# A change to a kernel

A Trainium2 kernel in Tile. Each change is traced through the code before it is run; then its result is given, and at the end why.

## The inputs

From the reference program:

~~~python
D_MODEL = 1024
BATCH = 1
SEQ = 1024
DEPTH = 2
CTX_LEN = 256
GRID_W = 64
HEAD_DIM = 64
DN_HEADS = 4
GA_HEADS = 4
GA_KV_HEADS = 2
WA_HEADS = 4
WA_KV_HEADS = 2
FT_GROUPS = 4
FT_GROUP_DIM = 64
D_MIX = (DN_HEADS + GA_HEADS + WA_HEADS) * HEAD_DIM + FT_GROUPS * FT_GROUP_DIM
DN_DIM = DN_HEADS * HEAD_DIM
DN_COLS = 4 * DN_DIM + 4 * DN_HEADS
GA_COLS = (GA_HEADS + 2 * GA_KV_HEADS) * HEAD_DIM
WA_COLS = (WA_HEADS + 2 * WA_KV_HEADS) * HEAD_DIM
FT_COLS = FT_GROUPS * FT_GROUP_DIM
IN_COLS = DN_COLS + GA_COLS + WA_COLS + FT_COLS
CONV_W = 3
DN_CHUNK = 64
Q_BLOCK = 128
WINDOW = 128
ROPE_THETA = 10000.0
FFN_HIDDEN = 256 * math.ceil(8 * D_MODEL / (3 * 256))
N_MOD = 6
EPS = 1e-6
NEG_INF = -1e30
kernel_name = 'hybrid_dit_deltanet_gqa_window_fourier'
_drawn_inputs = setup_inputs
def setup_inputs(seed: int = 0) -> dict:
    key = jax.random.key(seed)
    ks = jax.random.split(key, 22)
    f32 = jnp.float32
    def normal(k, shape, scale):
        return jax.random.normal(k, shape, f32) * scale
    def gain(k, shape):
        return 1.0 + 0.02 * jax.random.normal(k, shape, f32)
    dt = jnp.exp(jax.random.uniform(ks[11], (DEPTH, 2, DN_HEADS), f32, math.log(1e-3), math.log(1e-1)))
    return {
        'x': normal(ks[0], (BATCH, SEQ, D_MODEL), 1.0),
        'c': normal(ks[1], (BATCH, D_MODEL), 1.0),
        'ctx': normal(ks[2], (BATCH, CTX_LEN, D_MODEL), 1.0),
        'c_ctx': normal(ks[3], (D_MODEL,), 1.0),
        'norm1_g': gain(ks[4], (DEPTH, D_MODEL)),
        'norm2_g': gain(ks[5], (DEPTH, D_MODEL)),
        'w_ada': normal(ks[6], (DEPTH, D_MODEL, N_MOD * D_MODEL), 0.5 * D_MODEL ** -0.5),
        'b_ada': normal(ks[7], (DEPTH, N_MOD * D_MODEL), 0.01),
        'w_in': normal(ks[8], (DEPTH, D_MODEL, IN_COLS), D_MODEL ** -0.5),
        'dn_conv_w': normal(ks[9], (DEPTH, CONV_W, 3 * DN_DIM), CONV_W ** -0.5),
        'dn_A_log': jnp.log(jax.random.uniform(ks[10], (DEPTH, 2, DN_HEADS), f32, 1.0, 16.0)),
        'dn_dt_bias': dt + jnp.log(-jnp.expm1(-dt)),
        'dn_norm_g': gain(ks[12], (DEPTH, HEAD_DIM)),
        'ga_q_norm': gain(ks[13], (DEPTH, HEAD_DIM)),
        'ga_k_norm': gain(ks[14], (DEPTH, HEAD_DIM)),
        'wa_q_norm': gain(ks[15], (DEPTH, HEAD_DIM)),
        'wa_k_norm': gain(ks[16], (DEPTH, HEAD_DIM)),
        'wa_sink': normal(ks[17], (DEPTH, WA_HEADS), 0.5),
        'w_out': normal(ks[18], (DEPTH, D_MIX, D_MODEL), D_MIX ** -0.5),
        'w_ffn_gate': normal(ks[19], (DEPTH, D_MODEL, FFN_HIDDEN), D_MODEL ** -0.5),
        'w_ffn_up': normal(ks[20], (DEPTH, D_MODEL, FFN_HIDDEN), D_MODEL ** -0.5),
        'w_ffn_down': normal(ks[21], (DEPTH, FFN_HIDDEN, D_MODEL), FFN_HIDDEN ** -0.5),
    }
def setup_inputs(seed=0):
    import zlib
    import numpy as np
    out = dict(_drawn_inputs(seed))
    spreads = {}
    factors = {'ctx': 3.663,
     'norm1_g': 8.0,
     'norm2_g': 6.386,
     'b_ada': 3.875,
     'dn_norm_g': 8.0,
     'ga_q_norm': 8.0,
     'ga_k_norm': 8.0,
     'wa_q_norm': 8.0,
     'wa_k_norm': 8.0,
     'wa_sink': 8.0}
    for name, (base, spread) in spreads.items():
        noise = np.random.default_rng([zlib.crc32(name.encode()), seed]).standard_normal(out[name].shape)
        drawn = base * np.exp(spread * noise) if base else spread * noise
        out[name] = jnp.asarray(drawn.astype(out[name].dtype))
    for name, factor in factors.items():
        out[name] = (out[name] * factor).astype(out[name].dtype)
    return out
~~~

## The kernel

This version passes the check below. Parts that the changes do not touch are left out, as marked.

~~~python
import math
from contextlib import ExitStack
from itertools import chain, cycle
import numpy as np
import concourse.bass as bass
import concourse.tile as tile
from concourse import mybir
F32 = mybir.dt.float32
F32R = mybir.dt.float32r
BF16 = mybir.dt.bfloat16
AF = mybir.ActivationFunctionType
ALU = mybir.AluOpType
AX = mybir.AxisListType
PSUM = bass.MemoryType.PSUM
DRAM = bass.MemoryType.DRAM
D = 1024
SEQ = 1024
CTX = 256
L = 2
HID = 2816
NHID = HID // 128
EPS = 1e-6
NB = (512, 512, 256)
CT = 2
PN1, PN2, PBA, PCV, PDG, PDT, PAL, PSK, NPAR = 0, 8, 16, 64, 82, 83, 91, 99, 103
# ... lines 26 to 32 stand in the diff
        self.tc, self.nc, self.ins, self.out = tc, tc.nc, ins, out
        self.dbg = dbg or {}
        nc = tc.nc
        self.V, self.A, self.G, self.T, self.S = nc.vector, nc.scalar, nc.gpsimd, nc.tensor, nc.sync
        self.pool = ctx.enter_context(tc.tile_pool(name="sb", bufs=1))
        self.pp = ctx.enter_context(tc.tile_pool(name="ps", bufs=1, space=PSUM))
        self.dp = ctx.enter_context(tc.tile_pool(name="dr", bufs=1, space=DRAM))
        self.n = 0
        self.bufs = dict(CFG)
        self.group = None
        self.table, self.marker, self.since = None, None, []
    def nm(self, s):
        self.n += 1
        return f"{s}_{self.n}"
# ... lines 47 to 49 left out
    def t(self, tag, shape, dt=F32, bufs=None):
        return self.pool.tile(shape, dt, name=self.nm(tag), tag=tag, bufs=bufs or self.bufs.get(tag, 2))
    def u8(self, dt=F32, name="u8"):
        return self.t("u8", [128, 2048], dt)
    def s2(self, dt=F32):
        return self.t("s2", [128, 512], dt)
    def u4(self, dt=F32):
        return self.t("u4", [128, 1024], dt)
    def z4(self, dt=F32):
        return self.t("z4", [128, 1024], dt)
    def k1(self, dt=F32):
        return self.t("k1", [128, 256], dt)
    def w(self, dt=F32):
        return self.t("w", [128, 1088], dt)
# ... lines 64 to 66 left out
    def ps(self):
        return self.pp.tile([128, 512], F32, name=self.nm("b1"), tag="b1", bufs=4)
    def d1(self):
        return self.pp.tile([128, 512], F32, name=self.nm("d1"), tag="d1", bufs=2)
    def d2(self):
        return self.pp.tile([128, 2, 512], F32, name=self.nm("d2"), tag="d2", bufs=1)
# ... lines 73 to 76 left out
    def act(self, out, in_, f, **kw):
        s = TABLES.get(f)
        if s is None:
            return self.A.activation(out, in_, f, **kw)
        if s != self.table:
            m = self.A.preload_act_table_set(s)
            for o in self.since:
                self.after(m, o)
            self.table, self.marker, self.since = s, m, []
        i = self.A.activation(out, in_, f, **kw)
        self.after(i, self.marker)
        self.since.append(i)
        return i
    def after(self, i, o):
        self.tc.add_manual_dep(i.ins, o.ins.name, mybir.DependencyInfo(
            mybir.DependencyClass.NoSync, mybir.DependencyReason.DATA), reason="table set")
    def inorder(self, group):
        if self.group:
            self.after(group[0], self.group[-1])
        self.group = group
    def tt(self, out, a, b, op, eng=None):
        return (eng or self.V).tensor_tensor(out=out, in0=a, in1=b, op=op)
    def stt(self, out, a, s, b, o0, o1):
        return self.V.scalar_tensor_tensor(out=out, in0=a, scalar=s, in1=b, op0=o0, op1=o1)
    def mm(self, out, l, r, start=True, stop=True):
        return self.T.matmul(out, l, r, start=start, stop=stop)
    def split(self, src, hi, lo, lo_eng=None):
        self.A.copy(hi, src)
        self.tt(lo, src, hi.bitcast(F32), ALU.subtract, lo_eng)
    def wload(self, src, n, lo_eng=None):
        raw, hi, lo = self.w(), self.w(F32R), self.w(F32R)
        self.last = self.S.dma_start(out=raw[:, :n], in_=src)
        self.split(raw[:, :n], hi[:, :n], lo[:, :n], lo_eng or self.G)
        return hi, lo
    def consts(self):
        i = self.ins
        self.cst = self.one([128, NCST])
        self.S.dma_start(out=self.cst[:, :CRP], in_=i["cst"][:, :CRP])
        self.bcst = self.one([128, NBCST], BF16)
        self.S.dma_start(out=self.bcst, in_=i["bcst"])
# ... lines 117 to 119 left out
        self.blk = c[:, CBK:CBK + 128]
# ... lines 121 to 144 left out
        self.S.dma_start(out=cc, in_=i["cc"])
        self.cs = self.one([128, 8, 32])
# ... lines 147 to 149 left out
        for r in range(2):
            self.S.dma_start(out=self.cd[r].rearrange("(k p) -> p k", p=128), in_=self.cs[:, :, r])
# ... lines 152 to 155 left out
        for l in range(L):
# ... lines 157 to 159 left out
            self.nea.append(n)
        self.sk8, self.nsk8 = [], []
        for l in range(L):
            n = self.one([128, 4])
            self.V.tensor_scalar(out=n, in0=self.par[l][:, PSK:PSK + 4], scalar1=8.0, scalar2=None, op0=ALU.mult)
            self.sk8.append(n)
            n = self.one([128, 4])
            self.V.tensor_scalar(out=n, in0=self.sk8[-1], scalar1=-1.0, scalar2=None, op0=ALU.mult)
            self.nsk8.append(n)
        self.mod = [self.one([128, 2, 6, 8]) for _ in range(L)]
        self.mod2 = self.one([128, 2, 6, 8])
        self.am = [self.one([128, 2, 2, 8]) for _ in range(L)]
    def ada(self, l, md):
        ps = self.ps()
        src = self.ins["wada"][l]
        for k in range(8):
            raw = self.w()
            self.last = self.S.dma_start(out=raw[:, :1024], in_=src[k * 128:(k + 1) * 128, md * 1024:(md + 1) * 1024])
            for g in range(4):
                self.mm(ps[32 * g:32 * g + 32, :256], self.cs[:, k, :], raw[:, g * 256:(g + 1) * 256], k == 0, k == 7)
            yield
        m4 = self.k1()
        self.A.copy(m4, ps[:, :256])
# ... lines 183 to 191 left out
        yield
    def scales(self, l, md):
        if md in (1, 4):
            w = 0 if md == 1 else 1
            pn = self.par[l][:, (PN1, PN2)[w]:(PN1, PN2)[w] + 8]
            for r in range(2):
                self.stt(self.am[l][:, r, w, :], self.mod[l][:, r, md, :], 1.0, pn, ALU.add, ALU.mult)
    def ada_v(self, l, mds, raws):
        dump = self.t("k1", [128, 512], BF16)
        cb = [s.rearrange("p a b c -> p (a b c)") for s in self.st]
        for kh in range(2):
            for r in range(2):
                d = self.S.dma_start(out=cb[r], in_=self.cd[r:r + 1, kh * 512:kh * 512 + 512].broadcast_to([128, 512]))
                self.after(d, self.last)
            acc = (self.mod[l], self.mod2)[kh]
            for md in mds:
                for j in range(4):
                    raw = raws()
                    d = self.S.dma_start(out=raw, in_=self.ins["wadt"][l, md, kh, j])
                    self.after(d, self.last)
                    for m in range(2):
                        x = raw[:, 512 * m:512 * m + 512]
                        for r in range(2):
                            self.V.scalar_tensor_tensor(out=x if r else dump[:, :512], in0=x, scalar=1.0, in1=cb[r], op0=ALU.mult, op1=ALU.mult,
                                                        accum_out=acc[:, r, md, 2 * j + m:2 * j + m + 1])
                    yield
                if kh:
                    ba = self.par[l][:, PBA + md * 8:PBA + md * 8 + 8].unsqueeze(1).broadcast_to([128, 2, 8])
                    mod = self.mod[l][:, :, md, :]
                    self.tt(mod, mod, self.mod2[:, :, md, :], ALU.add)
                    self.tt(mod, mod, ba, ALU.add)
                    self.scales(l, md)
    def act_tiles(self, blk, dt=F32, tags=None):
        n = NB[blk]
# ... lines 226 to 233 stand in the diff
            if after:
                self.after(d, after)
        return x
    def norm(self, x, blk, l, which, h, late=False):
        n, r = NB[blk], int(blk == CT)
        ps = None
        for k in range(8):
            sq = self.s2()[:, :n]
            self.act(sq, x[k], AF.Square)
            if k if late else k % 2:
                self.tt(ss, ss, sq, ALU.add, self.V if which else self.G)
            else:
                ss = sq
            if k == 7 or (not late and k % 2):
                if ps is None:
                    ps = self.d1()[:, :n]
                self.mm(ps, self.ones, ss, late or k == 1, k == 7)
            yield
        sh = self.mod[l][:, r, 3 * which, :]
        am = self.am[l][:, r, which, :]
        rs = self.s2()[:, :n]
        self.act(rs, ps, AF.Ln, scale=1.0 / D, bias=self.eps)
        self.act(rs, rs, AF.Exp, scale=-0.5)
        if which and blk != CT:
            yield from self.operands_norm(x, blk, am, sh, rs, h)
            return
        th = tl = None
        if blk == 1:
            th, tl = {0: "y4", 1: "y4", 2: "y4"}, {0: "o4", 1: "o4"}
        hi = self.act_tiles(blk, F32R, th)[0]
        if which:
            t = self.u8(F32R).rearrange("p (k n) -> p k n", n=n)
            lo = [t[:, k] for k in range(8)]
        else:
            lo = self.act_tiles(blk, F32R, tl)[0]
        h[blk] = hi, lo
        for k in range(8):
            t = self.s2()[:, :n]
            self.stt(t, x[k], am[:, k:k + 1], rs, ALU.mult, ALU.mult)
            self.act(hi[k], t, AF.Identity, bias=sh[:, k:k + 1])
            self.stt(lo[k], t, sh[:, k:k + 1], hi[k].bitcast(F32), ALU.add, ALU.subtract)
# ... lines 275 to 298 stand in the diff
        ks = list(ks)
        out = []
        for j, k in enumerate(ks):
            a, b = first and j == 0, last and j == len(ks) - 1
            out.append(self.mm(ps, wh(k), xh(k), a, False))
            out.append(self.mm(ps, wh(k), xl(k), False, False))
            out.append(self.mm(ps, wl(k), xh(k), False, b))
        return out
    def wk(self, w, cols=128):
        return tuple((lambda k, v=t[:, :8 * cols].rearrange("p (k c) -> p k c", c=cols): v[:, k, :]) for t in w)
    def part(self, src, tile, eng=None):
        n = math.prod(src.shape[1:])
        hl = tile[:, :n], tile[:, n:2 * n]
        self.split(src, *((t.rearrange("p (c f) -> p c f", f=src.shape[2]) if len(src.shape) == 3 else t) for t in hl), eng)
        return hl
    def left(self, a, ct=False):
        (a11, a12), (a21, a22) = a
        n = math.prod(a11.shape[1:])
        eng = iter(LOS * 2)
        def add(x, y, op):
            t = self.s2()[:, :n]
            if len(x.shape) == 3:
                t = t.rearrange("p (c f) -> p c f", f=x.shape[2])
            self.tt(t, x, y, op, self.G)
# ... lines 323 to 405 stand in the diff
            for u in range(2):
                raws = [self.w()[:, :1024] for _ in range(2)]
                for e, raw in enumerate(raws):
# ... lines 409 to 415 stand in the diff
                        self.act(s, c, AF.Silu)
                    else:
                        self.tt(s, s, c, ALU.mult, self.G if j else self.V)
                for e, s in enumerate(sc):
                    if u == 0:
                        self.act(s, two[:, e, :256], AF.Silu)
                    else:
                        self.tt(s, s, two[:, e, :256], ALU.mult)
                        self.S.dma_start(out=hdc[p, :, 256 * e:256 * e + 256], in_=s)
                if 2 * p + u > 0:
                    for _ in range(3):
                        next(side, None)
            self.S.dma_start(out=hd[p], in_=sg)
        for _ in side:
            pass
# ... lines 431 to 473 stand in the diff
        for b in blks:
            ps = self.ps()[:, :NB[b]]
            self.fm(ps, w, (lambda k: h[b][0][k], lambda k: h[b][1][k]))
            evict(b, ps)
    def proj_tm(self, l, g, blks, h, evict, ab=(), bg=None):
        cols = 272 if g == 0 else 256
        src = self.ins["wt0"][l] if g == 0 else self.ins["wt"][l, g - 1]
        ws = [self.wload(src[kh], 4 * cols, self.V if CT in blks and kh else self.G) for kh in range(2)]
        ws = [[t[:, :4 * cols].rearrange("p (k c) -> p k c", c=cols) for t in w] for w in ws]
        for b in blks:
            n = 16 if b in ab else cols
            for j in range(NB[b] // 128):
                ps = self.ps()[:, :n]
                sl = slice(j * 128, (j + 1) * 128)
                for k in range(8):
                    wh, wl = ws[k // 4][0][:, k % 4, :n], ws[k // 4][1][:, k % 4, :n]
                    xh, xl = h[b][0][k][:, sl], h[b][1][k][:, sl]
                    self.mm(ps, xh, wh, k == 0, False)
                    self.mm(ps, xh, wl, False, False)
                    self.mm(ps, xl, wh, False, k == 7)
# ... lines 494 to 496 left out
    def dn_new(self, lat, l, with_o):
        s = Seq()
        s.lat, s.l, s.with_o = lat, l, with_o
        s.T, s.blks = (8, (0, 1)) if lat else (2, (CT,))
        s.ab = self.t("ab", [128, 8, 16])
        if lat:
            kq = {(a, b): self.u4().rearrange("p (j n) -> p j n", j=2) for b in range(2) for a in range(2)}
            vt = {b: self.u4().rearrange("p (a n) -> p a n", a=2) for b in range(2)}
            s.kqb = lambda a, b: kq[a, b]
            s.vtb = lambda a, b: vt[b][:, a, :]
        else:
            kq = self.u4().rearrange("p (a j n) -> p a j n", a=2, j=2)
            vv = self.u4()
            vt = vv[:, :512].rearrange("p (a n) -> p a n", a=2)
            s.o4 = [vv[:, 512:].rearrange("p (t c) -> p t c", c=256)]
            S = self.u4().rearrange("p (d s i) -> p d s i", d=2, i=64)
# ... lines 513 to 516 left out
        s.dr = [self.dram([128, 2, 768]) for _ in range(s.T)]
# ... lines 518 to 520 left out
    def blocks(self):
        for d in range(2):
            for q in range(4):
                yield d, q, slice(32 * q, 32 * q + 32), slice(32 * (q % 2), 32 * (q % 2) + 32)
    def dn_conv(self, s, m, b, ps):
        n, a = NB[b], m % 2
        dst = s.vtb(a, b) if m < 2 else s.kqb(a, b)[:, 1 if m < 4 else 0, :]
        w = self.par[s.l][:, PCV + 3 * m:PCV + 3 * m + 3]
        self.act(dst, ps, AF.Copy, scale=w[:, 1:2])
        self.stt(dst[:, 1:n], ps[:, 0:n - 1], w[:, 0:1], dst[:, 1:n], ALU.mult, ALU.add)
        self.stt(dst[:, 0:n - 1], ps[:, 1:n], w[:, 2:3], dst[:, 0:n - 1], ALU.mult, ALU.add)
        if b == 0:
            e = self.t("edge", [128, 1], bufs=4)
            self.V.tensor_copy(e, ps[:, n - 1:n])
            s.edge[m] = (e, dst)
            return
        if b == 1:
            e, d0 = s.edge.pop(m)
            self.stt(dst[:, 0:1], e, w[:, 0:1], dst[:, 0:1], ALU.mult, ALU.add)
            self.stt(d0[:, 511:512], ps[:, 0:1], w[:, 2:3], d0[:, 511:512], ALU.mult, ALU.add)
            self.act(d0, d0, AF.Silu)
        self.act(dst, dst, AF.Silu)
    def dn_l2(self, s, a, j, b):
        n = NB[b]
        x = s.kqb(a, b)[:, j, :]
        z = self.z4()
        sq, rs = z[:, :n], z[:, 512:512 + n]
        self.tt(sq, x, x, ALU.mult, self.G)
        ps = self.d1()[:, :n]
        self.mm(ps, self.blk, sq)
        self.act(rs, ps, AF.Ln, bias=self.eps)
        self.act(rs, rs, AF.Exp, scale=-0.5, bias=self.ln8 if j == 1 else 0.0)
        self.tt(x, x, rs, ALU.mult)
    def dn_gates(self, s):
        T, par = s.T, self.par[s.l]
# ... lines 556 to 561 left out
        self.V.tensor_scalar(out=u[:, :, 8:16], in0=ab[:, :, 8:16], scalar1=-1.0, scalar2=None, op0=ALU.mult)
# ... lines 563 to 567 left out
        G = sm("g_g")
        self.tt(G, u[:, :, 0:8], bc(self.nea[s.l]), ALU.mult)
        ps = self.d1()
# ... lines 571 to 573 left out
        s.G, s.BC, s.KD = G, sm("g_bc"), sm("g_kd")
# ... lines 575 to 578 left out
        for d in range(2):
            hs = slice(4 * d, 4 * d + 4)
# ... lines 581 to 588 left out
        for c in range(2):
            ph = self.d1()[:, :T * 8]
            hc = slice(64 * c, 64 * c + 64)
# ... lines 592 to 603 left out
        ps = self.d1()
# ... lines 605 to 610 left out
    def dn_gram(self, s, t, dc):
# ... lines 612 to 614 left out
        for c in range(2):
            cs = slice(64 * c, 64 * c + 64)
# ... lines 617 to 622 left out
        for a in range(2):
            cs = slice(256 + a * 128, 384 + a * 128)
# ... lines 625 to 639 left out
        self.S.dma_start(out=s.dr[t][:, :, 0:n], in_=ki[:, :, 0:n])
        self.S.dma_start(out=s.dr[t][:, :, 512:], in_=v.unsqueeze(1).broadcast_to([128, 2, 256]))
    def dn_solve(self, s):
        ns = 4 * s.T
        V = self.V
# ... lines 645 to 652 left out
        for j in range(1, 31):
            n = 31 - j
            for d in range(2):
                z, eng = zs[d].rearrange("p (r i) -> p r i", i=32), (V, V if s.lat else self.G)[d]
# ... lines 657 to 706 left out
    def dn_scan(self, s):
# ... lines 708 to 710 left out
        T, nj = s.T, 2 if s.with_o else 1
        if s.lat:
            s.o4 = [self.t("o4", [128, 1024]).rearrange("p (t c) -> p t c", c=256) for _ in range(2)]
        slot = lambda j: s.o4[j // 4][:, j % 4, :]
        half = [slice(0, 64), slice(64, 128)]
        for i in range(2 * T):
# ... lines 717 to 719 left out
            for d in range(2):
                R = half[ch[d] % 2]
                src = s.dr[ch[d] // 2][R, d, :]
# ... lines 723 to 742 left out
            for h in range(4):
                hs = slice(64 * h, 64 * h + 64)
                for d in range(2):
                    R = half[ch[d] % 2]
# ... lines 747 to 750 left out
            for a in range(2):
                for d in range(2):
                    R, cs = half[ch[d] % 2], slice(128 * a, 128 * a + 128)
# ... lines 754 to 767 left out
            if s.with_o:
                for h in range(4):
                    hs = slice(64 * h, 64 * h + 64)
                    for d in range(2):
                        R = half[ch[d] % 2]
# ... lines 773 to 784 left out
    def dn_out(self, s, zd, y):
        par, T, n = self.par[s.l], s.T, min(4, s.T)
        for G, o4 in enumerate(s.o4):
# ... lines 788 to 802 left out
            for a in range(2):
                q = p[:, a, :128 * n].rearrange("p (u q i) -> p u q i", q=4, i=64)
                for k in range(2):
# ... lines 806 to 808 left out
                    for v in range(2):
                        src = q[:, :, (0, 3)[v] if k == 0 else 1 + v, :]
# ... lines 811 to 822 left out
        self.V.tensor_scalar(out=v, in0=ms, scalar1=scale, scalar2=EPS, op0=ALU.mult, op1=ALU.add)
# ... lines 824 to 827 left out
        self.V.tensor_scalar(out=v, in0=v, scalar1=-0.5, scalar2=1.5, op0=ALU.mult, op1=ALU.add)
        self.tt(ms, y, v, ALU.mult)
    def qk_norm(self, l, ps, nh, gi, t, xn, sw, out):
# ... lines 831 to 834 left out
        self.V.tensor_reduce(out=ms, in_=h3(sw), axis=AX.X, op=ALU.add)
# ... lines 836 to 845 left out
        x4, s4 = (ap.rearrange("p (h s f) -> p h s f", s=2, f=32) for ap in (xn, sw))
        h2 = lambda ap: ap.rearrange("p (h f) -> p h f", f=32)
# ... lines 848 to 869 left out
    def kv_load(self, l, g, K):
        for b in (CT, 0, 1):
# ... lines 872 to 898 left out
            for j in range(0, nt, 2):
# ... lines 900 to 906 left out
                src = vr[:, j:j + 2].rearrange("p t (h i) -> p t h i", h=2)
# ... lines 908 to 917 left out
        ps = self.d1() if g else self.ps()
# ... lines 919 to 930 left out
    def scores(self, l, g, K, q1, q2, loc, t):
        mx = self.t("mx", [128, 4, 4])
        for h in range(4):
# ... lines 934 to 941 left out
            else:
# ... lines 943 to 945 left out
                two = self.d1().rearrange("p (e n) -> p e n", e=2)
# ... lines 947 to 949 left out
                if loc:
                    two = self.d2()
# ... lines 952 to 975 left out
        ps = (self.d1() if g else self.ps())[0:64, :128]
# ... lines 977 to 980 left out
    def attend(self, l, g, b, j, K, sc, y):
# ... lines 982 to 984 left out
        for i in range(0, len(keys), 2):
            for kv in range(2):
# ... lines 987 to 1000 left out
                P, hl = self.s2(), (self.w if g else self.u4)(F32R)
                hi, lo = hl[:, :w], hl[:, 512:512 + w]
# ... lines 1003 to 1009 left out
                for a, (kb, kt) in enumerate(kk):
                    v = K[kb][2][kt][:, kv]
                    cs = slice(256 * a, 256 * a + 256)
# ... lines 1013 to 1045 left out
    def u_load(self, l, b):
        n = NB[b] // 128
        raw, hi, lo = (x[:, :256 * n].rearrange("p (t c) -> p t c", c=256)
                       for x in (self.u4(), self.u4(F32R), self.u4(F32R)))
        self.S.dma_start(out=raw, in_=self.ud[l, b])
# ... lines 1051 to 1057 left out
    def fourier(self, l, y):
# ... lines 1059 to 1070 left out
        for e in range(2):
            pz = [self.ps() for _ in range(2)]
            uh = lambda z, t, c: ul[e][z][:, t, c * 128:(c + 1) * 128]
            for k2 in range(2):
                hi, lo = (t[:, :1024].rearrange("p (t n) -> p t n", t=2) for t in
# ... lines 1076 to 1102 left out
    def fourier_ctx(self, y):
        hi, lo = (t[:, :512].rearrange("p (t n) -> p t n", t=2) for t in self.wload(self.ins["tabc"], 512))
# ... lines 1105 to 1127 left out
    def layer(self, l, H, pre=iter(()), side=iter(())):
# ... lines 1129 to 1131 left out
        self.S.dma_start(out=self.gn, in_=i["gn"][l])
# ... lines 1133 to 1160 left out
        for m in range(8):
            if wc or m not in (2, 3, 6, 7):
                self.proj_fm(l, m, (CT,), H, z_evict(m) if m > 5 else lambda b, ps: self.dn_conv(sc, m, b, ps))
                next(pre, None)
                next(pre, None)
        for g, ev in tm:
            if wc or g in (0, 1, 3):
                self.proj_tm(l, g, (CT,), H, ev, () if wc else (0,), bg=lambda: [next(pre, None) for _ in range(2)])
        for _ in pre:
            pass
        gc = chain(self.dn_prep(sc), self.dn_solve(sc))
        for _ in range(7 if wc else 5):
            next(gc)
        sl = self.dn_new(True, l, True)
        for m in range(8):
            self.proj_fm(l, m, (0, 1), H, z_evict(m) if m > 5 else lambda b, ps: self.dn_conv(sl, m, b, ps))
            for _ in range(2):
                next(gc, None)
            for _ in range(3):
                next(side, None)
        for _ in gc:
            pass
        self.ab.update({0: sl.ab[:, 0:4], 1: sl.ab[:, 4:8]})
        l2 = self.dn_l2s(sl)
        self.proj_tm(l, 0, (0, 1), H, qev[0], bg=lambda: [next(l2, None), next(side, None)])
        for _ in side:
            pass
# ... lines 1188 to 1190 left out
        step = lambda: next(dn, None)
        for g, ev in tm[1:]:
            self.proj_tm(l, g, (0, 1), H, ev, bg=step)
        ch = self.s2()[:, :256]
        self.S.dma_start(out=ch, in_=i["chan"])
        ct = self.s2(F32R).rearrange("p (u z c) -> p u z c", u=2, z=2)
        self.chn = [ct[:, u] for u in range(2)]
        self.split(ch.rearrange("p (z c) -> p z c", z=2), self.chn[0], self.chn[1], self.V)
        if wc:
            self.fourier_ctx(y)
        for _ in self.fourier(l, y):
            step()
        for _ in self.kv_load(l, 0, K[0]):
            step()
        blks = (CT, 0, 1) if wc else (0, 1)
        xn, h2, norms = {}, {}, {}
        gate = self.mod[l][:, :, 2, :]
        def parts(b):
            yh, yl = {}, {}
            for g in (1, 2, 3, 0):
# ... lines 1211 to 1214 left out
                tag = "y4" if b == 1 and g in ((1, 2) if wc else ()) else "u4"
                hi = self.t(tag, [128, 1024], F32R)
                if b == 0 and wc:
                    if g in (1, 3):
                        low = self.u8(F32R)
                    lo = low[:, 1024:] if g in (2, 0) else low[:, :1024]
                elif b == 1 and g:
                    lo = self.t("u4" if g == 3 else "o4", [128, 1024], F32R)
                else:
                    lo = self.u8(F32R)[:, :1024] if b == 1 else self.u4(F32R)
                self.split(f, *(t.rearrange(form, k=2, n=NB[b]) for t in (hi, lo)), self.V if g in (1, 2) else self.G)
                hi, lo = (t.rearrange("p (g k n) -> p g k n", k=2, n=NB[b]) for t in (hi, lo))
                for e in range(hi.shape[1]):
                    for k in range(2):
                        yh[2 * (g // 2 * 2 + e if b == CT else g) + k] = hi[:, e, k]
                        yl[2 * (g // 2 * 2 + e if b == CT else g) + k] = lo[:, e, k]
            return (lambda k: yh[k]), (lambda k: yl[k])
        xd = {"xT": self.dp.tile([2, 4, 128, 1024], F32, name=self.nm("xd"), tag=self.nm("xd")),
              "ctxT": self.dp.tile([2, 128, 1024], F32, name=self.nm("xd"), tag=self.nm("xd"))}
# ... lines 1234 to 1247 stand in the diff
                    self.stt(xn[b][m], ps, gate[:, int(b == CT), m:m + 1], xn[b][m], ALU.mult, ALU.add)
                    if b == CT:
                        d = xd["ctxT"][m // 4].rearrange("p (k n) -> p k n", k=4)[:, m % 4]
                    else:
                        d = xd["xT"][b, m // 2].rearrange("p (k n) -> p k n", k=2)[:, m % 2]
                    self.S.dma_start(out=d, in_=xn[b][m])
                if m:
                    for b in group:
                        next(norms[b])
                for _ in range(2 * len(prev) + (m == 0)):
                    next(beside, None)
        tiles = [(g, b, j) for g in range(2) for b in blks for j in range(NB[b] // 128)]
        nt = len(tiles) // 2
        queue = [self.queries(l, *tiles[0])]
        kvl = self.kv_load(l, 1, K[1])
        for n in range(len(tiles) + 1):
            if n == nt:
                for c in range(2):
                    hi = self.nmr[0][:, 4:8]
                    for nm in self.nmr:
                        if c == 0:
                            self.A.copy(nm[:, 4:8], self.sk8[l])
                        else:
                            self.tt(nm[:, 8:12], self.sk8[l], hi.bitcast(F32), ALU.subtract)
            if n == nt - 3:
                next(kvl)
                next(kvl)
            if n == nt - 1:
                for _ in chain(dn, kvl):
                    pass
            gens = []
            if n < len(tiles) - 1:
                queue.append(self.queries(l, *tiles[n + 1]))
            if n < len(tiles):
                gens.append(self.scores(l, tiles[n][0], K[tiles[n][0]], *queue[n]))
            if n > 0:
                g, b, j = tiles[n - 1]
                gens.append(self.attend(l, g, b, j, K[g], queue[n - 1], y))
            c = 0
            while gens:
                gens = [x for x in gens if next(x, self) is not self]
                c += 1
                if c % 3 == 0:
                    step()
                    if n >= nt:
                        next(dno, None)
        for _ in dno:
            pass
        project(blks[:-1], ())
        project(blks[-1:], blks[:-1])
        for _ in norms[blks[-1]]:
            pass
        nxt = {}
        norms.clear()
        def last(b, m, x):
            if l == L - 1:
# ... lines 1304 to 1313 stand in the diff
        return nxt, chain(*norms.values())
    def dn_l2s(self, s):
        for b in s.blks:
            for a in range(2):
                for j in range(2 if s.with_o else 1):
                    self.dn_l2(s, a, j, b)
                    yield
    def dn_prep(self, s, l2=True):
        if l2:
            yield from self.dn_l2s(s)
        if s.lat:
            s.S = [self.u8().rearrange("p (s i) -> p s i", i=64) for _ in range(2)]
        self.dn_gates(s)
        yield
        dc = self.dn_decay(s, 0)
        for t in range(s.T):
            nxt = self.dn_decay(s, t + 1) if t + 1 < s.T else None
            self.dn_gram(s, t, dc)
            dc = nxt
# ... lines 1333 to 1336 left out
            yield
    def run(self):
        self.consts()
        self.qd, self.kvd, self.ud = {}, {}, {}
        z = {0: "z4", 1: "z4"}
        x = {CT: self.xload(CT, self.ins, z)}
        for md in (1, 0):
            for _ in self.ada(0, md):
                pass
        xs = {"xT": self.dp.tile([2, 4, 128, 1024], F32, name="xs", tag="xs")}
        self.xsrc = [self.ins, xs]
        H = {}
        for _ in self.norm(x[CT], CT, 0, 0, H):
            pass
        def rest():
            for b in (0, 1):
                yield from self.norm(self.xload(b, self.ins, {} if b else {**z, 2: "o4", 3: "o4"}, self.last), b, 0, 0, H)
        H, rest = self.layer(0, H, rest(),
                       self.ada_v(0, range(2, 6), lambda: self.t("u8", [128, 2048])[:, :1024]))
        self.layer(1, H, rest)
def both(*gens):
    gens = list(gens)
    while gens:
        for g in list(gens):
            try:
                yield next(g)
            except StopIteration:
                gens.remove(g)
def alt(*engs):
    it = cycle(engs)
    return lambda: next(it)
class Seq:
    pass
def _consts():
    import ml_dtypes
    p = np.arange(128)
    same = (p[:, None] // 64) == (p[None, :] // 64)
# ... lines 1374 to 1385 left out
    b[:, BDN:BDN + 128] = np.where(np.stack([f, r], 1), 0.0, -1e30).reshape(128, 128)
# ... lines 1387 to 1392 left out
    rope = np.stack([cos, -sin, sin], 1).reshape(8, 128, 3, 32).transpose(1, 0, 2, 3).reshape(128, 768)
# ... lines 1394 to 1402 left out
    tabl = tabl.reshape(2, 2, 2, 128, 512).transpose(0, 1, 3, 2, 4).reshape(2, 2, 128, 1024)
    c, s = table(CTX)
    tabc = np.concatenate([c, s], -1).reshape(2, 128, 256).transpose(1, 0, 2).reshape(128, 512)
    a = 2 * np.pi * ((q[:, None] * q[None, :]) % 64) / 64
    chan = np.zeros((128, 2, 128))
    for z, m in enumerate((np.cos(a), np.sin(a))):
        for h in range(2):
            chan[64 * h:64 * h + 64, z, 64 * h:64 * h + 64] = m / 256.0
    return {"cst": cst, "bcst": b.astype(ml_dtypes.bfloat16), "tabl": tabl.astype(np.float32),
            "tabc": tabc.astype(np.float32), "chan": chan.reshape(128, 256).astype(np.float32)}
def _layout(i):
    i = {k: np.asarray(v) for k, v in i.items()}
    o = {}
    o["xT"] = i["x"][0].T.reshape(4, 2, 128, 2, 512).transpose(3, 0, 2, 1, 4).reshape(2, 4, 128, 1024)
    o["ctxT"] = i["ctx"][0].T.reshape(2, 4, 128, 256).transpose(0, 2, 1, 3).reshape(2, 128, 1024)
    o["cc"] = np.stack([i["c"][0], i["c_ctx"]], -1).reshape(8, 128, 2).transpose(1, 0, 2).reshape(128, 16)
    o["wada"] = i["w_ada"]
    o["wadt"] = i["w_ada"].reshape(L, 2, 512, 6, 4, 2, 128).transpose(0, 3, 1, 4, 6, 5, 2).reshape(L, 6, 2, 4, 128, 1024)
    w = i["w_in"]
    def fm(w, n):
        return w.reshape(L, 8, 128, n, 128).transpose(0, 3, 2, 1, 4).reshape(L, n, 128, 1024)
    def tm(w):
        c = w.shape[-1]
        return w.reshape(L, 2, 4, 128, c).transpose(0, 1, 3, 2, 4).reshape(L, 2, 128, 4 * c)
    o["wdn"] = fm(np.concatenate([w[:, :, 512:768], w[:, :, 0:256], w[:, :, 256:512], w[:, :, 768:1024]], -1), 8)
    o["wt0"] = tm(w[:, :, 1024:1296])
# ... lines 1429 to 1436 stand in the diff
    cv = np.concatenate([cv[:, :, 512:768], cv[:, :, 0:256], cv[:, :, 256:512]], -1)
    cv = cv.reshape(L, 3, 6, 128).transpose(0, 3, 2, 1).reshape(L, 128, 18)
    dg = np.concatenate([i["dn_norm_g"]] * 2, -1).reshape(L, 128, 1)
    o["par"] = np.concatenate(
        [col(i["norm1_g"]), col(i["norm2_g"]), col(i["b_ada"]), cv, dg, row(i["dn_dt_bias"]), row(i["dn_A_log"]),
         row(i["wa_sink"])], -1)
    o["gn"] = np.concatenate([row(i[k]) for k in ("ga_q_norm", "ga_k_norm", "wa_q_norm", "wa_k_norm")], -1)
    o.update(_consts())
    return {k: np.ascontiguousarray(v) for k, v in o.items()}
def kernel(**inputs):
# ... lines 1447 to 1456 left out
    y = np.asarray(r.results[0]["yT"]).reshape(2, 4, 128, 2, 512).transpose(0, 4, 1, 3, 2)
    return np.ascontiguousarray(y).reshape(1, SEQ, D)
~~~

## The check

Each version is built for the chip and then run in the instruction-level simulator with its race detector on. The run must end, and the outputs must be finite and agree with the reference within bounds. A version can fail by a data race, a semaphore race, a deadlock, NaN or inf, wrong values, a read of memory that it has not written, or a refusal by the build. The simulator fills memory that was never written with NaN and refuses most reads of bytes that still belong to an earlier tile. Tile gives a tile its slot at its first write; tiles of one tag take their slots in the order in which the code first writes them, while other ready work may be reordered; a deadlock over slots is found when the kernel is built.

## Change 1, to the kernel above

~~~diff
--- before.py
+++ after.py
@@ -26,7 +26,7 @@
 CID, CTF, CTR, CBK, CON, CTL, CRP, NCST = 0, 128, 256, 384, 512, 640, 768, 1536
 BID, BDN, BWA, NBCST = 0, 128, 256, 640
 TABLES = {AF.Silu: "silu_and_others", AF.Exp: "natural_log_exp_and_others", AF.Ln: "natural_log_exp_and_others"}
-AHEAD, LOS = 0, (0, 1, 0, 1, 0, 1, 0, 1)
+PAIRS, LOS = 1, (0, 0, 1, 0, 0, 1, 0, 0)
 CFG = dict(u4=21, z4=4, o4=2, y4=3, u8=2, w=8, s2=6, k1=4)
 class Kern:
     def __init__(self, ctx, tc, ins, out, dbg=None):
@@ -226,8 +226,10 @@
         per = 1024 // n
         ts = [self.t((tags or {}).get(j, "u4"), [128, 1024], dt).rearrange("p (k n) -> p k n", n=n) for j in range(8 // per)]
         return [ts[k // per][:, k % per, :] for k in range(8)], ts
-    def xload(self, blk, src, tags=None, after=None):
+    def xload(self, blk, src, tags=None, after=None, tiles=None):
         x, ts = self.act_tiles(blk, tags=tags)
+        if tiles is not None:
+            tiles[blk] = [t.rearrange("p k n -> p (k n)") for t in ts]
         for j, t in enumerate(ts):
             s = src["ctxT"][j] if blk == CT else src["xT"][blk, j]
             d = self.S.dma_start(out=t, in_=s.rearrange("p (k n) -> p k n", n=NB[blk]))
@@ -275,24 +277,49 @@
             yield
     def operands_norm(self, x, b, am, sh, rs, h):
         T = h.setdefault("T", [{} for _ in range(4)])
-        h["x", b] = x
-        eng = alt(self.V, self.G)
+        eng = alt(self.V, self.V, self.G)
+        tiles = (self.t(t, [128, 1024], F32R) for t in
+                 (["y4"] * 3 + ["o4"] * 2 + ["u4"] * 11 + ["z4"] * 4 if b else ["u4"] * 8))
         def modulated(k):
             t = self.s2()
             self.stt(t, x[k], am[:, k:k + 1], rs, ALU.mult, ALU.mult)
             self.act(x[k], t, AF.Identity, bias=sh[:, k:k + 1])
+        def part(j, name, src):
+            hi, lo = next(tiles), next(tiles)
+            self.split(src, hi, lo, eng())
+            for e in range(2):
+                T[2 * j + e][name] = tuple(v[:, 512 * e:512 * e + 512] for v in (hi, lo))
+        def sub(dst, y, z):
+            self.tt(dst, y, z, ALU.subtract, eng())
+        x0 = h["x"][0]
         if b == 0:
-            for k in range(8):
-                modulated(k)
-                T[k % 4][k // 4 * 3] = self.part(x[k], self.u4(F32R), eng())
-                yield
+            for f in range(2):
+                for j in range(2):
+                    modulated(4 * f + 2 * j)
+                    modulated(4 * f + 2 * j + 1)
+                    part(j, ("11", "21")[f], x0[2 * f + j])
+                    yield
             return
-        tiles = (self.t(t, [128, 1024], F32R) for t in ["y4"] * 3 + ["o4"] * 2 + ["u4"] * 5 + ["z4"] * 2 + ["u4"] * 6 + ["z4"] * 2)
-        for k in range(4):
-            modulated(k)
-            modulated(4 + k)
-            T[k].update(self.operands(lambda f, t: h["x", t][4 * f + k], tiles, eng))
-            yield
+        x1 = h["x"][1]
+        for j in range(2):
+            modulated(2 * j)
+            modulated(2 * j + 1)
+            sub(x0[j], x1[j], x0[j])
+            part(j, "t1", x0[j])
+        for j in range(2):
+            modulated(4 + 2 * j)
+            modulated(5 + 2 * j)
+            sub(x0[j], x1[2 + j], x0[j])
+            part(j, "t2", x0[j])
+        for j in range(2):
+            sub(x0[2 + j], x0[j], x0[2 + j])
+            part(j, "22", x1[2 + j])
+        for j in range(2):
+            sub(x1[j], x1[2 + j], x1[j])
+            part(j, "t3", x1[j])
+        for j in range(2):
+            part(j, "t4", x0[2 + j])
+        yield
     def fm(self, ps, w, x, ks=range(8), first=True, last=True):
         wh, wl = w
         xh, xl = x
@@ -323,83 +350,53 @@
             return t
         def part(x):
             return self.part(x, self.w(F32R), (self.V, self.G)[next(eng)])
-        o = [part(a11)]
+        o = {"11": part(a11), "12": part(a12)}
+        if ct:
+            o["22"], o["21"] = part(a22), part(a21)
         s1 = add(a21, a22, ALU.add)
-        o.append(part(s1))
+        o["s1"] = part(s1)
         s2 = add(s1, a11, ALU.subtract)
-        o.append(part(s2))
-        o.append(part(a12))
-        o.append(part(add(a12, s2, ALU.subtract)))
-        o.append(part(add(a11, a21, ALU.subtract)))
-        o.append(part(a22))
-        if ct:
-            o.append(part(a21))
+        o["s2"] = part(s2)
+        o["s4"] = part(add(a12, s2, ALU.subtract))
+        o["s3"] = part(add(a11, a21, ALU.subtract))
+        if not ct:
+            o["22"] = part(a22)
         return o
-    def seven(self, A, T, fill=iter(())):
-        def prod(j):
+    def seven(self, A, T, fill=lambda: None):
+        def prod(a, b):
             ps = self.ps()
             for k, t in enumerate(T):
-                (wh, wl), (xh, xl) = (v[:, 128 * k:128 * k + 128] for v in A[j]), t[j]
+                (wh, wl), (xh, xl) = (v[:, 128 * k:128 * k + 128] for v in A[a]), t[b]
                 self.mm(ps, wh, xh, k == 0, False)
                 self.mm(ps, wh, xl, False, False)
                 self.mm(ps, wl, xh, False, k == len(T) - 1)
-            next(fill, None)
             return ps
         c11, c12, c21, c22 = (self.s2() for _ in range(4))
-        self.A.copy(c11, prod(0))
-        self.A.copy(c22, prod(1))
-        self.tt(c21, c11, prod(2), ALU.add)
+        self.A.copy(c11, prod("11", "11"))
+        p2 = prod("12", "21")
+        fill()
+        self.A.copy(c22, prod("s1", "t1"))
+        self.tt(c21, c11, prod("s2", "t2"), ALU.add)
+        self.tt(c11, c11, p2, ALU.add)
         self.tt(c12, c21, c22, ALU.add, self.G)
-        self.tt(c11, c11, prod(3), ALU.add)
-        self.tt(c12, c12, prod(4), ALU.add)
-        self.tt(c21, c21, prod(5), ALU.add)
+        self.tt(c12, c12, prod("s4", "22"), ALU.add)
+        self.tt(c21, c21, prod("s3", "t3"), ALU.add)
         self.tt(c22, c22, c21, ALU.add, self.G)
-        self.tt(c21, c21, prod(6), ALU.subtract)
+        self.tt(c21, c21, prod("22", "t4"), ALU.subtract)
         return c11, c12, c21, c22
-    def operands(self, get, tiles, eng):
-        sub = lambda x, y: (self.tt(t := self.s2(), x, y, ALU.subtract, eng()), t)[1]
-        part = lambda x: self.part(x, next(tiles), eng())
-        b12 = get(0, 1)
-        t1 = sub(b12, get(0, 0))
-        o = {1: part(t1)}
-        b22 = get(1, 1)
-        t2 = sub(b22, t1)
-        o[2] = part(t2)
-        t4 = sub(t2, get(1, 0))
-        t3 = sub(b22, b12)
-        o[4] = part(b22)
-        o[5] = part(t3)
-        o[6] = part(t4)
-        return o
     def ffn(self, l, xd, blks, T, hc, last):
         i, ct = self.ins, CT in blks
         gate = self.mod[l][:, :, 5, :]
         P = NHID // 2
         hd, hdc = self.dram([P, 128, 2048]), self.dram([P, 128, 512])
         side = self.ada_v(l + 1, range(6), lambda: self.w()[:, :1024]) if l + 1 < L else iter(())
-        def plain(j, ps, A, halves, hs, n):
-            for h, a in enumerate(halves):
-                for k in range(n):
-                    (wh, wl), (xh, xl) = (v[:, 128 * k:128 * k + 128] for v in A[a]), hs(h, k)
-                    self.mm(ps, wh, xh, h == 0 and k == 0, False)
-                    self.mm(ps, wh, xl, False, False)
-                    self.mm(ps, wl, xh, False, h == 1 and k == n - 1)
-                if h == 0:
-                    yield
-        def fill(A, two, hs, n):
-            g = plain(0, two[:, 0, :256], A, (0, 3), hs, n)
-            next(g)
-            yield
-            yield
-            yield
-            for _ in g:
-                pass
-            yield
-            yield
-            yield
-            for _ in plain(1, two[:, 1, :256], A, (7, 6), hs, n):
-                pass
-            yield
+        def plain(A, two):
+            for e, tiles in enumerate((("11", "12"), ("21", "22"))):
+                for k in range(8):
+                    wh, wl = (v[:, 128 * (k % 4):128 * (k % 4) + 128] for v in A[tiles[k // 4]])
+                    self.mm(two[:, e, :256], wh, hc[0][k], k == 0, False)
+                    self.mm(two[:, e, :256], wh, hc[1][k], False, False)
+                    self.mm(two[:, e, :256], wl, hc[0][k], False, k == 7)
         for p in range(P):
             sg = self.u8()
             sc = [self.k1() for _ in range(2)] if ct else ()
@@ -409,7 +406,7 @@
                     self.last = self.S.dma_start(out=raw, in_=i["wu" if u else "wg"][l, 2 * p + e])
                 A = self.left([(t[:, :512], t[:, 512:]) for t in raws], ct)
                 two = self.d2() if ct else None
-                cs = self.seven(A, T, fill(A, two, lambda h, k: (hc[0][4 * h + k], hc[1][4 * h + k]), 4) if ct else iter(()))
+                cs = self.seven(A, T, lambda: plain(A, two) if ct else None)
                 for j, c in enumerate(cs):
                     s = sg[:, 512 * j:512 * j + 512]
                     if u == 0:
@@ -431,43 +428,52 @@
         x = {}
         for b in blks:
             x[b] = self.xload(b, xd, {j: "z4" for j in range(4)} if b == 1 else {})
-        per = 2 if ct else 3
-        for c0 in range(0, P, per):
-            chunk = range(c0, min(c0 + per, P))
-            n = len(chunk)
-            tags = iter(["y4"] * 3 + ["o4"] * 2 + ["u4"] * 40)
-            tiles = (self.t(t, [128, 1024], F32R) for t in tags)
-            T2, H2 = [], []
-            eng = alt(self.V, self.G)
+        ring = cycle(["y4"] * 3 + ["o4"] * 2 + ["u4"] * (15 if ct else 17))
+        tile = lambda dt=F32R: self.t(next(ring), [128, 1024], dt)
+        eng = alt(self.V, self.V, self.G)
+        for c0 in range(0, P, PAIRS):
+            chunk = range(c0, min(c0 + PAIRS, P))
+            hid, w = [], {}
             for p in chunk:
-                raw = self.u8()
-                self.S.dma_start(out=raw, in_=hd[p])
-                get = lambda h, t: raw[:, 1024 * h + 512 * t:1024 * h + 512 * t + 512]
-                o = {0: self.part(get(0, 0), next(tiles), eng()), 3: self.part(get(1, 0), next(tiles), eng())}
-                T2.append({**o, **self.operands(get, tiles, eng)})
                 if ct:
                     rc = self.s2()
                     self.S.dma_start(out=rc, in_=hdc[p])
-                    H2.append(self.part(rc, next(tiles), eng()))
-            for q in range(4):
-                raws = [self.w()[:, :256 * n] for _ in range(2)]
-                for e, raw in enumerate(raws):
-                    self.last = self.S.dma_start(out=raw, in_=i["wd"][l, q, e, :, 256 * c0:256 * (c0 + n)])
-                A = self.left([[t.rearrange("p (c z f) -> p c z f", z=2, f=128)[:, :, z] for z in range(2)] for t in raws], ct)
-                two = self.d2() if ct else None
-                cs = self.seven(A, T2, fill(A, two, lambda h, k: tuple(v[:, 256 * h:256 * h + 256] for v in H2[k]), n)
-                                if ct else iter(()))
-                for j, c in enumerate(cs):
-                    m, b = 2 * q + j // 2, j % 2
-                    self.stt(x[b][m], c, gate[:, 0, m:m + 1], x[b][m], ALU.mult, ALU.add)
-                if ct:
-                    for e in range(2):
-                        m = 2 * q + e
-                        self.stt(x[CT][m], two[:, e, :256], gate[:, 1, m:m + 1], x[CT][m], ALU.mult, ALU.add)
-                if c0 + n == P:
+                    hc = self.part(rc, tile(), eng())
+                for e in range(2):
+                    raw, hi, lo = tile(F32), tile(), tile()
+                    self.S.dma_start(out=raw, in_=hd[p, :, 1024 * e:1024 * e + 1024])
+                    self.split(raw, hi, lo, eng())
+                    hid.append([tuple(v[:, 512 * b:512 * b + 512] for v in (hi, lo)) for b in range(2)])
+                    if ct:
+                        hid[-1].append(tuple(v[:, 256 * e:256 * e + 256] for v in hc))
+            raws = []
+            for j in range(2 * c0, 2 * c0 + len(hid)):
+                raws.append(tile(F32))
+                self.last = self.S.dma_start(out=raws[-1], in_=i["wd"][l, j])
+            def weights(h):
+                for j, raw in enumerate(raws):
+                    w[j, h] = self.part(raw[:, 512 * h:512 * h + 512], self.w(F32R), eng())
+            def product(b, m):
+                ps = self.ps()[:, :NB[b]]
+                for j, hd_ in enumerate(hid):
+                    wh, wl = (v[:, 128 * (m % 4):128 * (m % 4) + 128] for v in w[j, m // 4])
+                    self.mm(ps, wh, hd_[b][0], j == 0, False)
+                    self.mm(ps, wh, hd_[b][1], False, False)
+                    self.mm(ps, wl, hd_[b][0], False, j == len(hid) - 1)
+                self.stt(x[b][m], ps, gate[:, int(b == CT), m:m + 1], x[b][m], ALU.mult, ALU.add)
+            if c0 + PAIRS < P:
+                for h in range(2):
+                    weights(h)
                     for b in blks:
-                        for e in range(2):
-                            last(b, 2 * q + e, x[b])
+                        for m in range(4 * h, 4 * h + 4):
+                            product(b, m)
+            else:
+                weights(0)
+                weights(1)
+                for b in blks:
+                    for m in range(8):
+                        product(b, m)
+                        last(b, m, x[b])
         return x
     def proj_fm(self, l, m, blks, h, evict):
         w = self.wk(self.wload(self.ins["wdn"][l, m], 1024, self.G))
@@ -1234,14 +1240,13 @@
         def project(group, prev):
             wload = lambda m: self.wk(self.wload(i["wout"][l, m], 1024, self.G if m % 2 and len(group) == 1 else self.V))
             for b in group:
-                xn[b] = self.xload(b, self.xsrc[l], {j: "z4" for j in range(4)} if b == 1 else {})
-            ws = [wload(m) for m in range(AHEAD)]
+                xn[b] = self.xload(b, self.xsrc[l], {j: "z4" for j in range(4)} if b == 1 else {}, tiles=h2.setdefault("x", {}))
             ys = {b: parts(b) for b in group}
             for b in group:
                 norms[b] = self.norm(xn[b], b, l, 1, h2, True)
             beside = chain(*(norms[b] for b in prev))
             for m in range(8):
-                w = ws[m] if m < len(ws) else wload(m)
+                w = wload(m)
                 for b in group:
                     ps = self.ps()[:, :NB[b]]
                     self.fm(ps, w, ys[b], ks=(2, 3, 4, 5, 6, 7, 0, 1))
@@ -1304,10 +1309,13 @@
                 self.S.dma_start(out=self.out[b, m // 2, :, (m % 2) * 512:(m % 2 + 1) * 512], in_=x[m])
                 return
             if m == 0:
-                norms[b] = self.norm(x, b, l + 1, 0, nxt, True)
+                norms[b] = self.norm(x, b, l + 1, 0, nxt)
             next(norms[b])
             if b != CT:
                 self.S.dma_start(out=self.xsrc[1]["xT"][b, m // 2].rearrange("p (k n) -> p k n", k=2)[:, m % 2], in_=x[m])
+            p = norms[{0: CT, 1: 0}[b]] if b != CT else iter(())
+            next(p, None)
+            next(p, None)
         self.ffn(l, xd, blks, h2["T"], h2.get(CT), last)
         for _ in norms.pop(CT, ()):
             pass
@@ -1429,8 +1437,7 @@
     o["wt"] = np.stack([tm(w[:, :, a:a + 256]) for a in (1296, 1552, 1808, 2064)], 1)
     o["wout"] = fm(i["w_out"], 8)
     o["wg"], o["wu"] = fm(i["w_ffn_gate"], NHID), fm(i["w_ffn_up"], NHID)
-    o["wd"] = i["w_ffn_down"].reshape(L, NHID // 2, 2, 128, 4, 2, 128).transpose(0, 4, 5, 3, 1, 2, 6).reshape(
-        L, 4, 2, 128, NHID * 128)
+    o["wd"] = i["w_ffn_down"].reshape(L, NHID, 128, 1024)
     col = lambda a: a.reshape(L, -1, 128).transpose(0, 2, 1)
     row = lambda a: np.broadcast_to(a.reshape(L, 1, -1), (L, 128, a.size // L))
     cv = i["dn_conv_w"]
~~~

### Trace

1. The diff in order.
 - Constants: `AHEAD` goes, `PAIRS = 1` arrives, `LOS` changes. `CFG` stays u4=21, z4=4, o4=2, y4=3, u8=2, w=8, s2=6, k1=4.
 - `xload`: new `tiles` dict with flat [128,1024] views.
 - `operands_norm`: rewritten with whole-tile parts. Subtractions go in place into `x0` and `x1`; the tags come from a generator of 8 or 20 tiles.
 - `left`: returns a dict and has a new order of w tiles.
 - `seven`: keyed products in a new order, `fill` called once (b1, s2).
 - `operands` is removed. `plain` now writes both halves of `two` (d2).
 - `ffn` down projection: plain products over a `ring` of y4/o4/u4, `wd` indexed by hidden tile.
 - `project`: passes `tiles=h2.setdefault("x", {})`, no load-ahead.
 - `last`: early norm with `late=False`, plus two steps of the previous block's norm.
 - `_layout`: `wd` becomes (L, 22, 128, 1024).

2. `xload` views. For block 0, NB is 512 and `per` is 2, so there are four tiles and x[k] lies in tile k//2. The flat view joins k and n, which are contiguous. `h["x"][0]` is filled by `project(blks[:-1], ())`, before any norm of block 1. Names and bytes agree.

3. Algebra of `operands_norm`. Block 1 gives x0[j] = B12-B11 (t1), then x0[j] = B22-t1 (t2), x0[2+j] = t2-B21 (t4) and x1[j] = B22-B12 (t3). `seven` then forms c11 = P1, c22 = S1·T1, c21 = c11+S2·T2, c11 += A12·B21, c12 = c21+c22+S4·B22, c21 += S3·T3, c22 += c21, c21 -= A22·T4. That is the Winograd form, and c21 reads c11 before p2 is added. Values are right if the run gets there.

4. `left` in the ct case. Is there a cycle on w (8 slots)? First writes run raw0, raw1, 11, 12, 22, 21, s1, s2: eight slots. Part s4 needs a ninth. Product 11·11, product 12·21 and `plain` need only the first four parts, and after them 11, 12 and 21 have no reader left. The three slots come free without s4, so this closes.

5. `plain` and PSUM. `two[:, 0]` and `two[:, 1]` are 512 fp32 each, one 2 KiB bank apiece, so the two accumulation groups stay in separate banks. By the Trainium skill's PSUM page, the clearing by a group's first matmul covers one bank only. The halves "11","12" and "21","22" with k//4 match t[:, :512] and t[:, 512:].

6. Down projection, last chunk c0=10 with ct. Ring tiles: 1 for hc, 6 for hid, 2 for `raws`, nine in all. x[CT] holds 2 u4 and x[0] holds 4. The ring has 15 u4 places, so 6+15 = 21 fits. The norm of CT takes 4 u4. When block 0's norm wants 8, x[CT], the raws and hc are finished: at most 4 (x[0]) + 4 (hid) + 4 + 8 = 20. This closes too. `wd[l, j]` is [128,1024], and its columns 512h+128(m%4) are output group m.

7. Slots of `operands_norm` for block 1 in the layer that has CT. Who holds u4 on entry? CT's `hi = self.act_tiles(blk, F32R, th)[0]` with th None gives 2 u4 (its lo goes to u8). Block 0's `["u4"] * 8` gives 8, and x0 holds 4 because block 0 is loaded with an empty tag dict. x1 holds all 4 z4. The CT tiles and block 0's parts are read by every trip of the `ffn` loop, so they cannot go early.

8. The 20 tiles by hand, from `["y4"] * 3 + ["o4"] * 2 + ["u4"] * 11 + ["z4"] * 4`.
 - t1: y4, y4, y4, o4.
 - t2: o4, u4#1, #2, #3.
 - "22": #4 to #7.
 - t3, j=0: #8, #9.
 - t3, j=1: #10, #11.
 - t4: four z4.

 After t2, `sub(x0[2 + j], x0[j], x0[2 + j])` is the last read of x0[0] and x0[1], so two u4 go free. x0[2] and x0[3] now carry t4 and are read last by `part(j, "t4", x0[2 + j])`.

9. Count at t3, j=1: CT 2, block 0 parts 8, x0[2] and x0[3] 2, block 1 parts #1 to #9. That is 2+8+2+9 = 21, the whole tag. #10 and #11 therefore need both x0[2] and x0[3] gone.

10. Can other ready work free them? The t4 parts come later in the code but write another tag, so they may run ahead. z4 then: x1[0] is done after t3 j=0. x1[2] and x1[3] are done after the `sub(x1[j], x1[2 + j], x1[j])` pair, which needs no slot. Three z4 are free; x1[1] still waits for its part. t4 j=0 takes two of them and finishes with x0[2], so one u4 opens and #10 (the hi of t3 j=1) gets it. t4 j=1 writes its hi into the third z4.

11. What remains:
 - #11, the lo of t3 j=1, needs the u4 of x0[3].
 - x0[3] is freed after the `self.tt(lo, src, ...)` of t4 j=1, whose lo needs the fourth z4.
 - The fourth z4 is x1[1], freed only after the subtraction that writes #11.

 u4 stands at 2+8+1+10 = 21 and z4 at x1[1] plus three t4 tiles = 4.

12. Could an `ffn` matmul release something instead? "t3" is an operand of every `seven`. The first trip's c21 cannot finish without it, and the CT tiles and the other parts are still needed in trips 2 to 11. The old `operands` put its differences in s2 temporaries, so x0 and x1 were finished before the last parts wanted slots. The new in-place differences remove that. In the layer without CT, two fewer u4 are held and the same point fits: 0+8+2+11 = 21.

13. That CT stays in `blks` in layer 0 rests on the unprinted value of `wc`. The ct branches and the `norms` of CT that `last` reads in layer 0 both require it.

14. Weighing: algebra, banks, w slots and the down-projection ring all close. The cycle between u4 and z4 does not depend on the schedule and is met when the slots are assigned at build time. The forecast is a deadlock over slots in layer 0's second norm.

Verdict before the run: it deadlocks (chance of passing: 7 in 100).

### Result

The version deadlocked.

~~~text
DeadlockException: Deadlock detected!
Tile z4_1941_10557 (needed by I-10559, InstTensorTensor from kernel.py::98) is waiting for a slot of tag 'z4' of pool 'sb' (bufs=4); all of that tag's slots are held by z4_1828_10082, z4_1938_10552, z4_1939_10553, z4_1940_10556.
Tile u4_1937_10549 (needed by I-10551, InstTensorTensor from kernel.py::98) is waiting for a slot of tag 'u4' of pool 'sb' (bufs=21); all of that tag's slots are held by u4_1762_9534, u4_1846_10146, u4_1847_10147, u4_1872_10266, u4_1873_10267, u4_1876_10276, u4_1877_10277, u4_1880_10286, u4_1881_10287, u4_1889_10332, u4_1890_10333, u4_1925_10518, u4_1928_10528, u4_1929_10529, u4_1930_10533, u4_1931_10534, u4_1932_10538, u4_1933_10539, u4_1934_10543, u4_1935_10544, u4_1936_10548.
Tile b1_2025_11024 (needed by I-11025, InstMatmult from kernel.py::102) is waiting for a slot of tag 'b1' of pool 'ps' (bufs=4); all of that tag's slots are held by b1_1971_10725, b1_1972_10740, b1_1997_10921, b1_1998_10936.
Tile w_2010_10993 (needed by I-10994, InstTensorCopy from kernel.py::104) is waiting for a slot of tag 'w' of pool 'sb' (bufs=8); all of that tag's slots are held by w_1951_10575, w_1960_10598, w_1977_10771, w_1986_10794, w_2006_10983, w_2007_10984, w_2008_10987, w_2009_10990.
Tile s2_2016_11009 (needed by I-11010, InstTensorTensor from kernel.py::98) is waiting for a slot of tag 's2' of pool 'sb' (bufs=6); all of that tag's slots are held by s2_1964_10604, s2_1965_10605, s2_1990_10800, s2_1991_10801, s2_2012_10999, s2_2014_11004.
If the tiles on a line above must be live at the same time, raise bufs= for their tag or give some of them another tag.
  line 1460, in kernel: with tile.TileContext(nc, schedule_with_timeline_sim=True) as tc:
~~~

## Trying a fix

Steps 9 to 11 found it: `u4_1937` is #11, `z4_1941` the last t4 lo, and `z4_1828` likely x1[1]. Final parts plus held operands fill all 30 slots, so the last source needs space outside these tags; `u8` has a slot free once projection ends.

~~~diff
--- before.py
+++ after.py
@@ -312,6 +312,7 @@
             sub(x0[j], x1[2 + j], x0[j])
             part(j, "t2", x0[j])
+        t4 = self.u8()
         for j in range(2):
-            sub(x0[2 + j], x0[j], x0[2 + j])
+            sub(t4[:, 1024 * j:1024 * j + 1024], x0[j], x0[2 + j])
             part(j, "22", x1[2 + j])
         for j in range(2):
@@ -319,5 +320,5 @@
             part(j, "t3", x1[j])
         for j in range(2):
-            part(j, "t4", x0[2 + j])
+            part(j, "t4", t4[:, 1024 * j:1024 * j + 1024])
         yield
     def fm(self, ps, w, x, ks=range(8), first=True, last=True):
~~~

Both subtractions release all of x0 before t3, so u4 ends at 2+8+11 = 21. Then x1[1] leaves and t4 gets its four z4. CT's lo holds one `u8` slot and the t4 source the other, which must be free before the first `sg`; no z4 release depends on `sg`. The values are unchanged. The main risk is a later fault in the new down projection or early norms, which the deadlock hid. Chance of passing: 77 in 100.

The patched version passed the check.

The run confirms that with the t4 source in `u8` the build ends and the outputs agree; the patched version was not run on a chip. The patch cures the fault. It gives up the in-place t4 difference and occupies a `u8` slot that `sg` also uses, so while CT's lo holds the other slot the first write of `sg` waits for the last t4 split. Half-tile differences in `s2`, as in the removed `operands`, would be another place to mend, untested. That the second `u8` slot is free after projection partly rests on left-out lines.

## Why change 1 failed

The deciding rule comes from the message and the check's text: a tile takes its slot at its first write, and the slot is free only after the last use of the tile in it. A split reads its source while it writes `lo`, so the last source, here in a tile of its own, needs a slot beside both outputs. Before the change, the differences stood in `s2` tiles, outside the tags of the parts. The waits on `b1`, `w` and `s2` are likely downstream, in `ffn`, which needs "t3" and "t4".

On a chip. The build stops while the instructions are being ordered, so no program exists and nothing reaches a chip.

The trace in hindsight. Steps 8 to 11 decided it, by the real cause. Step 13 rested on the unprinted `wc`; the holders `u4_1846` and `u4_1847` make CT's presence likely. The failing run could not settle the closings of steps 3 to 6, since the build stopped before any program ran. The patched version leaves the lines of steps 4 to 6 as they were and computes the differences of step 3 with the same values, so its pass bears those closings out for this check.

To carry over. When a change computes differences in place in tiles that also feed later parts, write down, for each tag, what is held at the last allocations, the source of the last part included. Then check whether the tile that must go free waits on a slot whose holder in turn waits on that tile, within one tag or, as here, across two.
